# A change to a kernel

A Trainium2 kernel in raw Bass. Each change is traced through the code before it is run; then its result is given, and at the end why.

## The inputs

From the reference program:

~~~python
D_MODEL = 1024
BATCH = 1
SEQ = 256
DEPTH = 1
DEC_BATCH = 8
DEC_SEQ = 1
PAST_LEN = 2048
PAGE_SIZE = 128
MIX_W = D_MODEL
CONV_W = MIX_W // 2
CONV_GROUPS = 4
CONV_K = 3
RET_W = MIX_W // 2
RET_HEADS = 4
RET_HD = RET_W // RET_HEADS
RET_CHUNK = 128
ROPE_BASE = 10000.0
PROJ_W = 3 * CONV_W + 4 * RET_W
N_EXPERTS = 32
TOP_K = 4
D_FF = D_MODEL
SWIGLU_LIMIT = 7.0
SWIGLU_ALPHA = 1.702
EXPERT_BLOCK = 128
RMS_EPS = 1e-6
GN_EPS = 1e-5
kernel_name = "hymba_conv_retention_moe_step"
_drawn_inputs = setup_inputs
def setup_inputs(seed: int = 0) -> dict:
    key = jax.random.key(seed)
    ks = jax.random.split(key, 20)
    f32 = jnp.float32
    nrm = lambda k, s, sc: jax.random.normal(k, s, f32) * sc
    return {
        "x_prompt": nrm(ks[0], (BATCH, SEQ, D_MODEL), 1.0),
        "x_sample": nrm(ks[1], (DEC_BATCH, DEC_SEQ, D_MODEL), 1.0),
        "state_conv": nrm(ks[2], (DEPTH, DEC_BATCH, CONV_K - 1, CONV_W), 1.0),
        "state_ret": nrm(ks[3], (DEPTH, DEC_BATCH, RET_HEADS, RET_HD, RET_HD), 0.5),
        "norm_mix": 1.0 + nrm(ks[4], (DEPTH, D_MODEL), 0.02),
        "w_in": nrm(ks[5], (DEPTH, D_MODEL, PROJ_W), D_MODEL ** -0.5),
        "conv_w": nrm(ks[6], (DEPTH, CONV_K, CONV_W), CONV_K ** -0.5),
        "ret_norm": 1.0 + nrm(ks[7], (DEPTH, RET_W), 0.02),
        "w_out": nrm(ks[8], (DEPTH, MIX_W, D_MODEL), MIX_W ** -0.5),
        "norm_ffn": 1.0 + nrm(ks[9], (DEPTH, D_MODEL), 0.02),
        "w_router": nrm(ks[10], (DEPTH, D_MODEL, N_EXPERTS), D_MODEL ** -0.5),
        "b_router": nrm(ks[11], (DEPTH, N_EXPERTS), 0.01),
        "w_up": nrm(ks[12], (DEPTH, N_EXPERTS, D_MODEL, 2 * D_FF), D_MODEL ** -0.5),
        "b_up": nrm(ks[13], (DEPTH, N_EXPERTS, 2 * D_FF), 0.01),
        "w_down": nrm(ks[14], (DEPTH, N_EXPERTS, D_FF, D_MODEL), D_FF ** -0.5),
        "b_down": nrm(ks[15], (DEPTH, N_EXPERTS, D_MODEL), 0.01),
        "norm_final": 1.0 + nrm(ks[16], (D_MODEL,), 0.02),
    }
def setup_inputs(seed=0):
    import zlib
    import numpy as np
    out = dict(_drawn_inputs(seed))
    spreads = {}
    factors = {'ret_norm': 4.154, 'b_router': 2.799, 'b_up': 8.0, 'b_down': 22.117, 'norm_final': 8.176}
    for name, (base, spread) in spreads.items():
        noise = np.random.default_rng([zlib.crc32(name.encode()), seed]).standard_normal(out[name].shape)
        drawn = base * np.exp(spread * noise) if base else spread * noise
        out[name] = __import__('jax').numpy.asarray(drawn.astype(out[name].dtype))
    for name, factor in factors.items():
        out[name] = (out[name] * factor).astype(out[name].dtype)
    return out
~~~

## The kernel

This version passes the check below. Parts that the changes do not touch are left out, as marked.

~~~python
from contextlib import ExitStack
import concourse.bass as bass
from concourse import mybir
F32 = mybir.dt.float32
BF16 = mybir.dt.bfloat16
I32 = mybir.dt.int32
U32 = mybir.dt.uint32
ALU = mybir.AluOpType
ACT = mybir.ActivationFunctionType
AX = mybir.AxisListType
P = 128
D = 1024
SEQ = 256
NS = 8
T = SEQ + NS
CT = 3
CONV_W = 512
HEADS = 4
HD = 128
CHUNK = 128
PROJ = 7 * 512
E = 32
TOP = 4
FF = 1024
KT = D // P
CAP = 64
OVER = -(-T // CAP)
# ... lines 28 to 31 left out
W = 256
UC = 4
DC = 2
CPR = UC + DC
FIRST = CPR
RING = 9
TOK = [(0, 128), (128, 128), (256, NS)]
XC, GB, GC, Q, K, V, G = range(7)
ORDER = [K, Q, V, GC, XC, G, GB]
def hybrid_layer(nc, x_prompt, x_sample, state_conv, state_ret, norm_mix, w_in, conv_w, ret_norm, w_out,
                 norm_ffn, w_router, b_router, w_up, b_up, w_down, b_down, norm_final,
# ... lines 43 to 50 stand in the diff
                return ctx.enter_context(nc.sbuf_tensor(name, shape, dt))
            return sb
# ... lines 53 to 60 stand in the diff
        x_tok = sb("x_tok", [P, CT, D])
        h_tok = sb("h_tok", [P, CT, D])
        vec = sb("vec", [P, 104])
        pick = sb("pick", [P, CT, CAP])
        pick_b = sb("pick_b", [P, CT, CAP], BF16)
# ... lines 66 to 68 left out
        bias_up = sb("bias_up", [P, E, 2, KT])
        counts = sb("counts", [P, E], I32)
        most = sb("most", [P, 1], I32)
        bank = top.enter_context(nc.psum_tensor("bank", [P, 8, 512], F32))
        xn = ring_b[:, 2, 0:CT * D].rearrange("p (c d) -> p c d", c=CT)
# ... lines 74 to 76 left out
        landed = [sem(f"landed{s}") for s in range(RING)]
        slots_in = sem("slots_in")
        pick_ready = sem("pick_ready")
        out_done = sem("out_done")
        stream = [("u", 0, j) for j in range(UC)]
        for n in range(1, E):
# ... lines 83 to 93 stand in the diff
            def carve(pair, *shape):
                size = int(np.prod(shape))
                view = ring_b[:, pair, carved[pair]:carved[pair] + size]
                carved[pair] += size
                if len(shape) == 2:
                    return view.rearrange("p (a b) -> p a b", a=shape[0])
                return view.rearrange("p (a b c) -> p a b c", a=shape[0], b=shape[1])
            w_ring = ring_b[:, 2, :].rearrange("p (s k w) -> p s k w", s=2, k=KT)
            xnt = carve(0, KT, T)
            kr = carve(0, HEADS, T)
            rope = carve(0, 2, T)
# ... lines 105 to 116 stand in the diff
            u_pad = sb("u_pad", [P, HEADS, SEQ + 2])
            packed = sb("packed", [P, 3, NS * HEADS])
            u_s = sb("u_s", [P, HEADS, NS])
            k_tok = sb("k_tok", [P, 2, HEADS, HD])
            small = sb("small", [P, 16])
            state = ring_a[:, 5, :].rearrange("p (d e) -> p d e", e=HD)
            outer = ring_a[:, 4, :].rearrange("p (d e) -> p d e", e=HD)
# ... lines 124 to 126 left out
            v_part = h_tok[:, 1, 64:64 + HD]
            o_part = h_tok[:, 1, 192:192 + HD]
# ... lines 129 to 135 stand in the diff
            UPPER, MEAN, ONES, DECAY = 0, 1, 2, 3
            TOKEN_BANK = ((2, 3, 4), (5, 6, 4))
            decay = square[:, DECAY:DECAY + HEADS, :]
# ... lines 139 to 141 left out
            rows_in = sem("rows_in")
# ... lines 143 to 149 left out
            x_scaled = sem("x_scaled")
            rows_t = sem("rows_t")
            vec_ready = sem("vec_ready")
            xnt_psum = sem("xnt_psum")
# ... lines 154 to 187 left out
            lg_psum = sem("lg_psum")
# ... lines 189 to 203 left out
            lg_copied = sem("lg_copied")
            scale_ready = sem("scale_ready")
# ... lines 206 to 212 stand in the diff
            idxf = rt[:, 228:228 + CT * TOP].rearrange("p (c k) -> p c k", c=CT)
            gsum = rt[:, 252:252 + CT]
            mask = rt[:, 256:256 + CT * E].rearrange("p (c e) -> p c e", c=CT)
            ONEH = CT * TOP * E
            onehot = qr[:, :, :].rearrange("p h n -> p (h n)")[:, 0:ONEH].rearrange("p (c k e) -> p c k e", c=CT, k=TOP)
            prod = vt[:, :, :].rearrange("p h n -> p (h n)")[:, 0:ONEH].rearrange("p (c k e) -> p c k e", c=CT, k=TOP)
            idx8 = sb("idx8", [P, CT, 8], U32)
            b_up_sb = ring_a[0:E, 3, 0:2 * FF]
# ... lines 221 to 225 left out
            def mix_src(j):
                if j < 2 * len(ORDER):
                    at = ORDER[j // 2] * 512 + j % 2 * W
                    return w_in_v[:, :, at:at + W]
                j -= 2 * len(ORDER)
                return w_out_v[:, :, j * W:(j + 1) * W]
            def store_states(sp):
# ... lines 233 to 237 left out
                sp.dma_start(conv_prompt[0, 0], nc_rows[0:2, :]).then_inc(out_done, 16)
                sp.dma_start(conv_sample[0, :, 1, :], nc_rows[2:2 + NS, :]).then_inc(out_done, 16)
            @block.sync
            def _(sp):
                sp.dma_start(x_tok[:, 0, :], x_prompt[0, 0:P]).then_inc(x_in[0], 16)
                sp.dma_start(ident[:], c_square[:, 0, :]).then_inc(ident_in, 16)
# ... lines 244 to 246 left out
                sp.dma_start(rows[0:8, :], norm_mix.rearrange("a (k p) -> (a k) p", p=P)).then_inc(rows_in, 16)
                sp.dma_start(rows[8:12, :], ret_norm.rearrange("a (k p) -> (a k) p", p=P)).then_inc(rows_in, 16)
# ... lines 249 to 255 stand in the diff
                sp.dma_start(zeta[:], c_xi[:, HEADS, 0:HEADS]).then_inc(const_in, 16)
                sp.dma_start(route[:], c_route).then_inc(const_in, 16)
# ... lines 258 to 263 left out
                sp.dma_start(b_up_sb, b_up[0]).then_inc(bu_in, 16)
                sp.dma_start(conv_sample[0, :, 0, :], state_conv[0, :, 1, :]).then_inc(out_done, 16)
                for j in range(2, 2 * len(ORDER) + 4):
# ... lines 267 to 271 left out
                    if j >= 5:
# ... lines 273 to 279 left out
                        if j % 2 and k < 5:
                            sp.dma_start(ring_a[:, k, :], chunk_src(stream[k])).then_inc(landed[k], 16)
# ... lines 282 to 287 stand in the diff
                pool.memset(x_tok[:, 2, :], 0.0).then_inc(x_zero, 1)
                pool.memset(minus_half[:], -0.5).then_inc(g_chain, 1)
# ... lines 290 to 296 left out
                def scale(summed, at):
                    for c, (t0, n) in enumerate(TOK):
                        pool.wait_ge(summed, c + 1)
                        root(small[0:n, at + 3 + c:at + 4 + c], small[0:n, at + c:at + c + 1], RMS_EPS, n).then_inc(scale_ready, 1)
# ... lines 301 to 307 left out
            def _(pe):
                def turn(out, in_, n):
                    return pe.transpose(out, in_, ident[0:n, 0:n])
                pe.wait_ge(ident_in, 16)
                for k in range(KT):
                    for c, (t0, n) in enumerate(TOK):
                        if k == 0:
                            pe.wait_ge(x_scaled, c + 1)
# ... lines 316 to 323 stand in the diff
                        mm = turn(bank[:, k, t0:t0 + n], h_tok[0:n, c, k * P:(k + 1) * P], n)
                    mm.then_inc(xnt_psum, 1)
                def project(j):
                    for m in range(4):
                        i = 4 * j + m
                        slot = i // 2 % 2
                        if m % 2 == 0:
                            pe.wait_ge(win[slot], 16 * (i // 4 + 1))
# ... lines 332 to 337 left out
                        for k in range(KT):
                            mm = pe.matmul(bank[:, i % 4, 0:T], w_ring[:, slot, k, m % 2 * P:(m % 2 + 1) * P],
                                           xnt[:, k, :], start=(k == 0), stop=(k == KT - 1))
# ... lines 341 to 345 left out
                pe.wait_ge(const_in, 16 * 5)
                pe.wait_ge(xnt_ready, KT)
# ... lines 348 to 355 stand in the diff
                pe.wait_ge(k_rot, 1)
                pe.wait_ge(proj_out, 12)
                pe.wait_ge(q_rot, 1)
                pe.wait_ge(s_packed, 3)
                for a in range(3):
                    mm = turn(bank[0:HEADS * NS, 7, a * HD:(a + 1) * HD], packed[:, a, :], P)
                mm.then_inc(s_tok_psum, 1)
                pe.wait_ge(bu_ready, 1)
                for b, (src, c) in enumerate(((kr, 0), (kr, 1), (vt, 0), (vt, 1))):
                    if b == 3:
                        pe.wait_ge(s_tok, 1)
                    for h in range(HEADS):
                        mm = turn(bank[:, 4 + b, h * HD:(h + 1) * HD], src[:, h, c * P:(c + 1) * P], P)
# ... lines 369 to 371 left out
                for c in range(2):
                    for h in range(HEADS):
                        at = slice(c * CHUNK, (c + 1) * CHUNK)
                        mm = pe.matmul(bank[:, 6 + c, h * P:(h + 1) * P], kr[:, h, at], qr[:, h, at],
# ... lines 376 to 379 left out
                for c in range(2):
                    for h in range(HEADS):
                        mm = pe.matmul(bank[:, 6 + c, h * P:(h + 1) * P], k_tok[:, c, h, :], v_tok[:, c, h, :],
# ... lines 383 to 404 left out
                for h in range(HEADS):
                    pe.matmul(bank[:, 4 + h, 0:T], square[:, MEAN, :], tmp[:, h, :],
                              start=True, stop=True).then_inc(mean_psum, 1)
                next(last)
                for h in range(HEADS):
                    pe.wait_ge(dev_ready, h + 1)
                    pe.matmul(bank[:, 4 + h, 0:T], square[:, MEAN, :], vt[:, h, :],
# ... lines 412 to 414 left out
                for m in range(4):
                    mm = turn(bank[0:2 + NS, 4, m * P:(m + 1) * P], nc_t[:, m, :], P)
# ... lines 417 to 420 left out
                def by_token(m):
# ... lines 422 to 425 left out
                    for c, (t0, n) in enumerate(TOK):
                        turn(bank[0:n, TOKEN_BANK[m // 4][c], (m % 4) * P:(m % 4 + 1) * P], xnt[:, m, t0:t0 + n],
# ... lines 428 to 430 left out
                    pe.matmul(bank[0:E, 7, 0:T], w_rt[:, m, :], xnt[:, m, :], start=(m == 0),
                              stop=(m == KT - 1)).then_inc(lg_psum, 1)
                for m in range(KT):
                    slot = m // 2 % 2
                    if m % 2 == 0:
                        pe.wait_ge(win[slot], 16 * (len(ORDER) + m // 4 + 1))
# ... lines 437 to 440 left out
                    for k in (4, 5, 6, 7, 0, 1, 2, 3):
                        for c, (t0, n) in enumerate(TOK) if k == 0 else ():
                            pe.matmul(bank[:, m % 2, t0:t0 + n], x_tok[0:n, c, m * P:(m + 1) * P], ident[0:n, 0:n],
# ... lines 444 to 449 left out
                        mm = pe.matmul(bank[:, m % 2, 0:T], w_ring[:, slot, k, m % 2 * P:(m % 2 + 1) * P],
# ... lines 451 to 454 left out
                by_token(KT - 1)
                pe.wait_ge(lg_copied, 1)
                for c, (t0, n) in enumerate(TOK):
                    mm = turn(bank[0:n, 0, c * E:(c + 1) * E], lg_rows[:, t0:t0 + n], E)
                mm.then_inc(lg_psum, 1)
# ... lines 460 to 462 left out
                pe.matmul(bank[:, 3, 0:CT * E], square[:, UPPER, :], flat, start=True, stop=False)
                for b in range(1, CT):
                    mm = pe.matmul(bank[:, 3, b * E:CT * E], square[:, ONES, :], flat[:, 0:(CT - b) * E],
                                   start=False, stop=(b == CT - 1))
                mm.then_inc(rank_psum, 1)
                for c in range(CT):
                    mm = pe.matmul(bank[:, 4, 0:E], square[:, ONES, :], mask[:, c, :],
# ... lines 470 to 472 left out
            def _(act):
# ... lines 474 to 478 left out
                for c, (t0, n) in enumerate(TOK):
                    act.wait_ge(x_in[c], 16)
                    if c:
                        act.wait_ge(ssq_done, c)
# ... lines 483 to 490 stand in the diff
                    act.wait_ge(xnt_psum, k + 1)
                    nc.scalar.activation(xnt[:, k, :], bank[:, k, 0:T], ACT.Copy,
                                         scale=vec[:, k:k + 1]).then_inc(xnt_ready, 1)
                def out(j, dst, fn=ACT.Copy):
# ... lines 495 to 497 left out
                out(0, kr)
                act.wait_ge(bu_psum, 1)
                nc.scalar.activation(bias_up[:].rearrange("p e h j -> p (h j) e"),
                                     bank[:, 6, :].rearrange("p (j e) -> p j e", e=E), ACT.Copy).then_inc(bu_ready, 1)
                out(1, qr)
                out(2, vt)
                act.wait_ge(s_tok_psum, 1)
                nc.scalar.activation(sample32, bank[0:HEADS * NS, 7, 0:3 * HD].rearrange("p (a d) -> p a d", a=3),
                                     ACT.Copy).then_inc(s_tok, 1)
# ... lines 507 to 510 left out
                for b, dst in ((0, k_tok), (1, k_tok), (2, v_tok), (3, v_tok)):
                    act.wait_ge(kv_tok_psum, b + 1)
                    for h in range(HEADS):
                        ins = nc.scalar.activation(dst[:, b % 2, h, :], bank[:, 4 + b, h * HD:(h + 1) * HD], ACT.Copy,
# ... lines 515 to 518 left out
                for c in range(2):
                    act.wait_ge(o_psum, c + 1)
                    nc.scalar.activation(tmp[:, :, c * P:(c + 1) * P],
                                         bank[:, 4 + c, :].rearrange("p (h n) -> p h n", h=HEADS),
                                         ACT.Copy).then_inc(o_ready, 1)
# ... lines 524 to 532 left out
                nc.scalar.activation(nc_rows, bank[0:2 + NS, 4, :], ACT.Copy).then_inc(ncv_rows, 1)
                def squares(half):
                    for c, (t0, n) in enumerate(TOK):
                        act.wait_ge(ht_psum1, 3 * (4 * half + 3) + c + 1)
                        i = CT * half + c
                        if i:
                            act.wait_ge(ssq2, i)
                        at = (6, 9)[half] + c
                        nc.scalar.activation(junk[0:n, 0:2, :], bank[0:n, TOKEN_BANK[half][c], :]
                                             .rearrange("p (a b) -> p a b", a=2), ACT.Square, scale=D ** -0.5,
                                             accum_out=small[0:n, at:at + 1]).then_inc(ssq2, 1)
                for m in range(KT):
                    act.wait_ge(wo_psum, m + 1)
                    nc.scalar.activation(xnt[:, m, :], bank[:, m % 2, 0:T], ACT.Copy).then_inc(wo_out, 1)
# ... lines 547 to 550 left out
                act.wait_ge(lg_psum, KT)
                nc.scalar.activation(lg_rows, bank[0:E, 7, 0:T], ACT.Copy).then_inc(lg_copied, 1)
# ... lines 553 to 556 left out
                for c, (t0, n) in enumerate(TOK):
                    act.wait_ge(h_ready, CT + c + 1)
                    if c == 0:
                        act.wait_ge(wo_psum, KT)
                    nc.scalar.activation(xn[0:n, c, :], h_tok[0:n, c, :], ACT.Copy,
# ... lines 562 to 567 left out
            def _(dve):
# ... lines 569 to 604 left out
                tt(q_xi, qr[:, :, CHUNK:2 * CHUNK], xi[:], ALU.mult).then_inc(q_rot, 1)
# ... lines 606 to 667 left out
                for h in range(HEADS):
                    ts(sg[:, h, :], sg[:, h, :], vec[:, 8 + h:9 + h], None, ALU.mult).then_inc(v_chain, 1)
# ... lines 670 to 691 left out
                for half in range(2):
                    for c, (t0, n) in enumerate(TOK):
                        dve.wait_ge(ht_psum1, 3 * (4 * half + 3) + c + 1)
                        dve.wait_ge(ssq2, CT * half + c + 1)
                        nc.vector.tensor_copy(h_tok[0:n, c, half * 512:(half + 1) * 512],
                                              bank[0:n, TOKEN_BANK[half][c], :]).then_inc(h_ready, 1)
                dve.wait_ge(scale_ready, CT + 1)
                dve.wait_ge(lg_psum, KT + 1)
# ... lines 700 to 709 left out
                tt(gate, top, top8[:, :, 0:1].broadcast_to([P, CT, TOP]), ALU.subtract).then_inc(top_ready, 1)
# ... lines 711 to 728 left out
                tt(pick[:], slots[:, 0:CAP].rearrange("p (a s) -> p a s", a=1).broadcast_to([P, CT, CAP]),
                   rankm[:, :, 0:1].broadcast_to([P, CT, CAP]), ALU.is_equal).then_inc(pick_ready, 1)
# ... lines 731 to 735 left out
                link(nc.vector.tensor_reduce(most[:], counts[:], AX.X, ALU.max))
                link(tt(prod.rearrange("p c k e -> p (c k) e"), onehot.rearrange("p c k e -> p (c k) e"),
                        gate.rearrange("p c (k a) -> p (c k) a", a=1).broadcast_to(each), ALU.mult))
                link(nc.vector.tensor_reduce(gates[:], prod.rearrange("p c k e -> p c e k"), AX.X, ALU.add))
        with ExitStack() as ph:
            sb = make(ph)
            xg = sb("xg", [P, 512])
            xs = sb("xs", [P, 2, KT, CAP])
            h_rows = sb("h_rows", [P, FF])
            hb = sb("hb", [P, 2, KT, CAP])
            sig = sb("sig", [P, KT, CAP])
            av = sb("av", [P, KT, CAP])
# ... lines 748 to 752 left out
            b_down_sb = g_fin[0:E, :]
            rest = [ring_b[:, 2, CT * D:4 * FF], h_rows[:], ring_b[:, 2, CT * D:4 * FF]]
            st = sb("st", [P, 16])
            weighted = [h_rows[:, 0:512], h_rows[:, 512:1024], xg[0:NS, :]]
            rest_ready = [sem(f"rest_ready{c}") for c in range(CT)]
            second = [sem(f"second{c}") for c in range(CT)]
            split_done = sem("split_done")
            mm_done = sem("mm_done")
            xg_psum = sem("xg_psum")
# ... lines 762 to 784 left out
            bd_in = sem("bd_in")
            gf_in = sem("gf_in")
            last_in = [sem(f"last_in{p}") for p in range(2)]
# ... lines 788 to 797 left out
            stored = sem("stored")
            block = ph.enter_context(nc.Block())
# ... lines 800 to 815 stand in the diff
                k = eng.alloc_register(f"rounds_{eng.engine.name}")
                eng.reg_mov(k, 0)
                with eng.If(greatest > CAP):
                    with eng.Fori(1, OVER) as r:
                        if at_round is not None:
                            at_round(r)
                        with eng.Fori(0, E) as e:
                            count = eng.value_load(counts[0:1, bass.ds(e, 1)], min_val=0, max_val=T)
                            with eng.If(count > r * CAP):
                                body(e, eng.snap(k, min_val=0, max_val=E * OVER))
                                eng.reg_add(k, k, 1)
                    if after is not None:
                        after(eng.snap(k, min_val=0, max_val=E * OVER))
# ... lines 829 to 855 stand in the diff
                    sp.wait_ge(fin_rows, c + 1)
                    sp.dma_start(y_prompt[0, c * P:(c + 1) * P, :], h_tok[:, c, :]).then_inc(stored, 16)
# ... lines 858 to 861 left out
                sp.wait_ge(out_done, 16 * 3)
# ... lines 863 to 878 left out
            def _(pe):
                def gather(n):
# ... lines 881 to 889 left out
                    else:
                        if isinstance(n, int) and n == 2:
                            pe.wait_ge(split_done, CT)
                        parts = [(pick_b[:, c, :], xn_p[:, c, a, :]) for c in range(2) for a in range(3)]
                        parts.append((pick_b[0:64 + NS, 2, :], xn_s[0:64 + NS, :]))
                    for i, (marks, rows) in enumerate(parts):
                        for half in range(2):
                            mm = pe.matmul(bank[half * CAP:(half + 1) * CAP, X, :], marks, rows[:, half * 512:(half + 1) * 512],
                                           start=(i == 0), stop=(i == len(parts) - 1))
                    mm.then_inc(xg_psum, 1)
# ... lines 900 to 907 stand in the diff
                    pe.wait_ge(xs_ready, gathered)
                    if not (isinstance(n, int) and n == 0):
                        pe.wait_ge(spread_copied, n)
                    for c, (t0, m) in enumerate(TOK):
                        mm = pe.transpose(bank[:, X, t0:t0 + m], gated_pick[0:m, c, :], ident[0:m, 0:m])
                    mm.then_inc(spread_psum, 1)
                def up(n, j, src):
# ... lines 915 to 921 stand in the diff
                def turn_h(n):
                    pe.wait_ge(h_copied, 2 * n + 2)
                    if not (isinstance(n, int) and n == 0):
                        pe.wait_ge(biased, n)
                    for j in range(KT):
                        mm = pe.transpose(bank[:, HT + j // 4, j % 4 * P:(j % 4 + 1) * P], h_rows[:, j * P:(j + 1) * P],
                                          ident[:])
                    mm.then_inc(ht_psum, 1)
                def down(i, src):
                    for k in range(2):
                        for half in range(2):
                            mm = pe.matmul(bank[half * CAP:(half + 1) * CAP, Y, :], av[:, 2 * i + k, :],
                                           src[:, k * D + half * 512:k * D + (half + 1) * 512],
                                           start=(i == 0 and k == 0), stop=(i == KT // 2 - 1 and k == 1))
                    return mm
                def part(s, j):
                    return ring(s)[:, j % 2 * 2 * FF:(j % 2 + 1) * 2 * FF]
                def combine(n, c):
# ... lines 940 to 958 left out
                    for half in range(2):
                        at = slice(half * CAP, (half + 1) * CAP)
                        mm = pe.matmul(bank[0:m, at_bank + half, :], spread[at, n % 2 if isinstance(n, int) else 0, t0:t0 + m],
                                       y_rows[at, :], start=True, stop=True)
                    mm.then_inc(comb_psum, 1)
                def down_last(p, j, src):
                    for half in range(2):
                        mm = pe.matmul(bank[half * CAP:(half + 1) * CAP, YL[p], 0:256], av[:, j, :],
                                       src[:, j * 512 + half * 256:j * 512 + (half + 1) * 256],
                                       start=(j == 0), stop=(j == KT - 1))
                    return mm
                def combine_last(p, c):
# ... lines 971 to 976 left out
                    for half in range(2):
                        at = slice(half * CAP, (half + 1) * CAP)
                        mm = pe.matmul(bank[0:m, CL[i % 2] + half, 0:256], spread[at, (E - 1) % 2, t0:t0 + m],
                                       y_rows[at, p * 256:(p + 1) * 256], start=True, stop=True)
                    mm.then_inc(comb_psum, 1)
                def bias(c):
                    t0, m = TOK[c]
                    if c == 0:
                        pe.wait_ge(gt_ready, 1)
                        pe.wait_ge(bd_in, 16)
                    else:
                        pe.wait_ge(comb_added, c)
                    for half in range(2):
                        mm = pe.matmul(bank[0:m, C + half, :], gt[:, t0:t0 + m], b_down_sb[:, half * 512:(half + 1) * 512],
                                       start=True, stop=True)
                    mm.then_inc(comb_psum, 1)
                def ups(n):
                    pe.wait_ge(xs_ready, n + 1)
                    if n:
                        pe.wait_ge(h_copied, 2 * n)
# ... lines 997 to 1003 stand in the diff
                        if j == 0 and n == 1:
# ... lines 1005 to 1011 left out
                        if j == 2 and n == 0:
                            for c, (t0, m) in enumerate(TOK):
                                mm = pe.transpose(bank[0:E, C, t0:t0 + m], gates[0:m, c, :], ident[0:m, 0:m])
# ... lines 1015 to 1020 left out
                def downs(n):
                    pe.wait_ge(act_ready, n + 1)
                    if n:
                        pe.wait_ge(y_copied, n)
# ... lines 1025 to 1031 stand in the diff
                        if i == 0 and n < E - 1:
                            turn_h(n + 1)
                def downs_last():
                    pe.wait_ge(act_ready, E)
# ... lines 1036 to 1042 stand in the diff
                            mm = down_last(p, j, ring(s))
                            if j == KT - 1:
                                mm.then_inc(mm_done, 1)
# ... lines 1046 to 1063 left out
                def overflow(e, k):
# ... lines 1065 to 1069 left out
                    for j in range(UC):
                        pe.wait_ge(landed[j], k * 16 + landings(j) + 16)
                        up(n, 2 * j, part(j, 0))
                        up(n, 2 * j + 1, part(j, 1)).then_inc(mm_done, 1)
                    turn_h(n)
                    pe.wait_ge(act_ready, n + 1)
                    for i in range(DC):
                        pe.wait_ge(landed[UC + i], k * 16 + landings(UC + i) + 16)
                        down(2 * i, part(UC + i, 0))
                        down(2 * i + 1, part(UC + i, 1)).then_inc(mm_done, 1)
# ... lines 1080 to 1083 left out
            def _(act):
                def gather_out(n):
                    act.wait_ge(xg_psum, n + 1)
                    if not (isinstance(n, int) and n == 0):
                        act.wait_ge(xt_psum, n)
                    nc.scalar.activation(xg[:], bank[:, X, :], ACT.Copy).then_inc(xg_copied, 1)
                def spread_out(n):
# ... lines 1091 to 1093 left out
                    nc.scalar.activation(spread[:, n % 2 if isinstance(n, int) else 0, :], bank[:, X, 0:T],
                                         ACT.Copy).then_inc(spread_copied, 1)
                def h_out(n):
                    act.wait_ge(mm_done, ups_done(n))
# ... lines 1098 to 1104 stand in the diff
                    if not (isinstance(n, int) and n == 0):
                        act.wait_ge(act_ready, n)
                    nc.scalar.activation(sig[:], hb[:, 0], ACT.Sigmoid, scale=ALPHA).then_inc(sig_ready, 1)
                def y_out(n):
                    act.wait_ge(mm_done, downs_done(n))
                    act.wait_ge(comb_psum, CT + CT * n if isinstance(n, int) else 2 * CT + CT * n)
                    nc.scalar.activation(y_rows[:], bank[:, Y, :], ACT.Copy).then_inc(y_copied, 1)
                def y_out_last(p):
                    act.wait_ge(mm_done, place["d", E - 1, p] + 1)
                    if p == 0:
                        act.wait_ge(comb_psum, CT * E)
                    nc.scalar.activation(y_rows[:, p * 256:(p + 1) * 256], bank[:, YL[p], 0:256],
                                         ACT.Copy).then_inc(y_copied, 1)
# ... lines 1118 to 1122 left out
                def second_piece(c):
                    n = TOK[c][1]
                    act.wait_ge(rest_ready[c], 1)
                    nc.scalar.activation(piece(c, 1)[0:n], rest[c][0:n], ACT.Copy).then_inc(second[c], 1)
# ... lines 1127 to 1130 left out
                for n in range(E):
# ... lines 1132 to 1137 left out
                    if n == 0:
                        act.wait_ge(gt_psum, 1)
                        nc.scalar.activation(gt[:], bank[0:E, C, 0:T], ACT.Copy).then_inc(gt_ready, 1)
# ... lines 1141 to 1186 left out
            def _(dve):
                tt, ts, stt = nc.vector.tensor_tensor, nc.vector.tensor_scalar, nc.vector.scalar_tensor_tensor
                def at(e):
                    return slice(e, e + 1) if isinstance(e, int) else bass.ds(e, 1)
                def mark(n, e):
                    dve.wait_ge(xg_psum, n)
                    marks = pick if isinstance(n, int) and n < 2 else pick_b
                    tt(marks[:], slots[:, 0:CAP].rearrange("p (a s) -> p a s", a=1).broadcast_to([P, CT, CAP]),
                       rankm[:, :, e].broadcast_to([P, CT, CAP]), ALU.is_equal).then_inc(pick_ready, 1)
# ... lines 1196 to 1203 left out
                def x_out(n):
                    dve.wait_ge(xt_psum, n + 1)
                    if not (isinstance(n, int) and n < 2):
                        dve.wait_ge(mm_done, ups_done(n - 2) if isinstance(n, int) else LAST)
# ... lines 1208 to 1222 left out
                def activate(n, used):
# ... lines 1224 to 1229 left out
                    if used is not None:
                        dve.wait_ge(mm_done, used)
# ... lines 1232 to 1240 left out
                def remainder(c):
                    n = TOK[c][1]
                    if c == 2:
                        dve.wait_ge(split_done, 1)
                    tt(rest[c][0:n], xn[0:n, c, :], piece(c, 0)[0:n], ALU.subtract).then_inc(rest_ready[c], 1)
                def third_piece(c):
# ... lines 1247 to 1249 left out
                    tt(piece(c, 2)[0:n], rest[c][0:n], piece(c, 1)[0:n], ALU.subtract).then_inc(split_done, 1)
# ... lines 1251 to 1293 left out
                def next_ranks(r):
                    ts(rankm[:], rankm[:], -float(CAP), None, ALU.add).then_inc(ranks_moved, 1)
# ... lines 1296 to 1321 left out
def shape_constants():
# ... lines 1323 to 1332 left out
    xi = np.zeros((P, HEADS + 1, CHUNK), f)
# ... lines 1334 to 1337 left out
    half = HD // 2
    inv = (f(10000.0) ** (-np.arange(half, dtype=f) / f(half))).astype(f)
    at = np.concatenate([np.arange(SEQ), np.full(NS, 2048)]).astype(f)
# ... lines 1341 to 1358 left out
def build(nc, inputs):
# ... lines 1360 to 1362 left out
    for name, a in [(n, inputs[n]) for n in _INS] + list(consts.items()):
        a = np.ascontiguousarray(a)
        arrays[f"in_{name}"] = a
        args.append(nc.dram_tensor(f"in_{name}", a.shape, mybir.dt.from_np(a.dtype), kind="ExternalInput").ap())
# ... lines 1367 to 1376 left out
~~~

## The check

Each version is built for the chip and then run in the instruction-level simulator with its race detector on. The run must end, and the outputs must be finite and agree with the reference within bounds. A version can fail by a data race, a semaphore race, a deadlock, NaN or inf, wrong values, a read of memory that it has not written, or a refusal by the build. The simulator fills memory that was never written with NaN and refuses most reads of bytes that still belong to an earlier tile. The race detector takes semaphore waits and drains, with what follows from them, as order. Queue order serves between TensorE's matmuls and transposes, except in the row-tile case below; on another engine it does not order a compute instruction's write after an earlier compute instruction's read, whatever the distance. It also counts as data races, when nothing orders them, two engines on one PSUM bank and 32-partition quadrant, reads included; two matmuls from different row tiles of one tiling mode into one bank and quadrant; and two Pool instructions in which different Q7 cores both read or both write the same 16 partitions, the cores being counted from each operand's start partition. A wait on an engine's compute instruction covers its earlier compute instructions. Most reads of SBUF or PSUM bytes last written under another tensor's name are refused, padding included.

## Change 1, to the kernel above

~~~diff
--- before.py
+++ after.py
@@ -43,8 +43,8 @@
                  c_square, c_rope, c_xi, c_route, c_slots, gammas,
                  y_prompt, y_sample, conv_prompt, ret_prompt, conv_sample, ret_sample):
     import numpy as np
-    w_up_v = w_up[0].rearrange("e (c p k) n -> e c p (k n)", p=P, k=2)
-    w_down_v = w_down[0].rearrange("e (c p k) n -> e c p (k n)", p=P, k=4)
+    w_up_v = w_up[0].rearrange("e (c p k) n -> e c p (k n)", p=P, k=4)
+    w_down_v = w_down[0].rearrange("e (p k) n -> e p (k n)", p=P)
     with ExitStack() as top:
         def make(ctx):
             def sb(name, shape, dt=F32):
@@ -53,8 +53,8 @@
         def sem(name):
             return top.enter_context(nc.semaphore(name))
         sb = make(top)
-        ring_a = sb("ring_a", [P, FIRST, 4 * FF])
-        ring_b = sb("ring_b", [P, RING - FIRST, 4 * FF])
+        ring_all = sb("ring_all", [P, RING, 4 * FF])
+        ring_a, ring_b = ring_all[:, 0:FIRST, :], ring_all[:, FIRST:RING, :]
         ident = sb("ident", [P, P])
         slots = sb("slots", [P, P])
         minus_half = sb("minus_half", [P, 1])
@@ -83,11 +83,27 @@
             stream += [("u", n, j) for j in range(UC)] + [("d", n - 1, i) for i in range(DC)]
         stream += [("d", E - 1, i) for i in range(DC)]
         place = {chunk: s for s, chunk in enumerate(stream)}
+        LAST = len(stream)
+        paired = [s for s in range(RING + 1, LAST - 2, 2)]
+        def slot(s):
+            return s if s < RING else 0 if s == RING else 1 + (s - RING - 1) % (RING - 1)
+        uses, arrival = [0] * RING, []
+        for s in range(LAST):
+            if s - 1 in paired:
+                arrival.append(arrival[-1])
+            else:
+                uses[slot(s)] += 1
+                arrival.append((slot(s), 16 * uses[slot(s)]))
+        def chunk_rows(kind, e, j, n):
+            if kind == "u":
+                return w_up_v[e, j // 2][:, j % 2 * 4 * FF:(j % 2 + n) * 4 * FF]
+            return w_down_v[e][:, j * 4 * FF:(j + n) * 4 * FF]
         def chunk_src(chunk):
-            kind, e, j = chunk
-            return w_up_v[e, j] if kind == "u" else w_down_v[e, j]
+            return chunk_rows(*chunk, 1)
+        def pair_src(chunk):
+            return chunk_rows(*chunk, 2)
         def last_src(p, c):
-            return w_down[0, E - 1, c * 4 * P:(c + 1) * 4 * P, p * 512:(p + 1) * 512].rearrange("(p k) n -> p k n", k=4)
+            return w_down[0, E - 1].rearrange("(p k) n -> p k n", k=KT)[:, 4 * c:4 * c + 4, p * 512:(p + 1) * 512]
         with ExitStack() as ph:
             sb = make(ph)
             carved = [0, 0]
@@ -105,12 +121,12 @@
             w_rt = carve(0, KT, E)
             mix_in = carve(1, KT, T)
             v_tok = carve(1, 2, HEADS, HD)
-            square = carve(1, 7, P)
+            xi = carve(1, HEADS, CHUNK)
+            square = sb("square", [P, 7, P])
             qr = sb("qr", [P, HEADS, T])
             vt = sb("vt", [P, HEADS, T])
             sg = sb("sg", [P, HEADS, T])
             tmp = sb("tmp", [P, HEADS, T])
-            xi = sb("xi", [P, HEADS, CHUNK])
             zeta = sb("zeta", [P, HEADS])
             route = sb("route", [P, E + CT + 33])
             rows = sb("rows", [P, P])
@@ -129,7 +145,7 @@
             scores = h_tok[:, 2, :].rearrange("p (c h n) -> p c h n", c=2, h=HEADS)
             q_xi = h_tok[:, 0, 512:1024].rearrange("p (h n) -> p h n", h=HEADS)
             state1 = h_tok[:, 1, 512:1024].rearrange("p (h n) -> p h n", h=HEADS)
-            g_pairs = k_tok[0:4, 0, 0:2, :].rearrange("p h e -> p (h e)")
+            g_rows = k_tok[0:2, 0, :, :].rearrange("p h e -> p (h e)")
             nc_t = sb("nc_t", [P, HEADS, 2 + NS])
             nc_rows = v_tok[0:2 + NS, 0, :, :].rearrange("p h e -> p (h e)")
             b_rt = sb("b_rt", [P, E])
@@ -206,7 +222,7 @@
             eps_ready = sem("eps_ready")
             state1_out = sem("state1_out")
             state_out = sem("state_out")
-            rt = kr[:, :, :].rearrange("p h n -> p (h n)")
+            rt = qr[:, :, :].rearrange("p h n -> p (h n)")[:, CT * TOP * E:]
             logit = rt[:, 0:CT * E].rearrange("p (c e) -> p c e", c=CT)
             top8 = rt[:, 96:96 + CT * 8].rearrange("p (c e) -> p c e", c=CT)
             gate = rt[:, 216:216 + CT * TOP].rearrange("p (c k) -> p c k", c=CT)
@@ -249,7 +265,7 @@
                 sp.dma_start(rows[12:24, :], conv_w[0].rearrange("j (m p) -> (j m) p", p=P)).then_inc(rows_in, 16)
                 sp.dma_start(rows[24:88, :], state_conv[0].rearrange("b j (m p) -> (b j m) p", p=P)).then_inc(rows_in, 16)
                 sp.dma_start(rows[88:96, :], norm_ffn.rearrange("a (k p) -> (a k) p", p=P)).then_inc(rows_in, 16)
-                sp.dma_start(g_pairs, norm_ffn[0].rearrange("(c n) -> c n", c=4)).then_inc(rows_in, 16)
+                sp.dma_start(g_rows, norm_ffn[0].rearrange("(c n) -> c n", c=2)).then_inc(rows_in, 16)
                 sp.dma_start(square[:], c_square[:, 1:8, :]).then_inc(const_in, 16)
                 sp.dma_start(rope[:], c_rope).then_inc(const_in, 16)
                 sp.dma_start(xi[:], c_xi[:, 0:HEADS, :]).then_inc(const_in, 16)
@@ -282,6 +298,10 @@
                         elif j == 16:
                             sp.wait_ge(state_out, 16)
                             sp.dma_start(ring_a[:, 5, :], chunk_src(stream[5])).then_inc(landed[5], 16)
+                sp.wait_ge(lg_psum, KT)
+                sp.wait_ge(out_done, 16 * 3)
+                for s in range(FIRST, RING - 1):
+                    sp.dma_start(ring_b[:, s - FIRST, :], chunk_src(stream[s])).then_inc(landed[s], 16)
                 sp.wait_ge(state1_out, 16)
             @block.gpsimd
             def _(pool):
@@ -316,8 +336,8 @@
                         if k == 0 and c == 1:
                             pe.wait_ge(rows_in, 16 * 6)
                             turn(bank[:, 7, 0:96], rows[0:96, :], 96)
-                            for pair in range(2):
-                                mm = turn(bank[:, 7, 96 + 4 * pair:100 + 4 * pair], g_pairs[:, pair:2 * P - 1 + pair:2], 4)
+                            for k in range(4):
+                                mm = turn(bank[:, 7, 96 + 2 * k:98 + 2 * k], g_rows[:, k:4 * P - 3 + k:4], 2)
                             mm.then_inc(rows_t, 1)
                         if k == 7 and c == 0:
                             pe.wait_ge(vec_ready, 1)
@@ -348,8 +368,8 @@
                 run(0)
                 pe.wait_ge(bu_in, 16)
                 for j in range(2 * FF // P):
-                    at = j // 4 * 4 * P + j % 4
-                    mm = turn(bank[:, 6, j * E:(j + 1) * E], b_up_sb[:, at:at + 4 * P - 3:4], E)
+                    at = j // KT * FF + j % KT
+                    mm = turn(bank[:, 6, j * E:(j + 1) * E], b_up_sb[:, at:at + KT * P - KT + 1:KT], E)
                 mm.then_inc(bu_psum, 1)
                 run(1)
                 run(2)
@@ -483,8 +503,8 @@
                     nc.scalar.activation(junk[0:n], x_tok[0:n, c, :].rearrange("p (a b) -> p a b", a=4), ACT.Square,
                                          scale=D ** -0.5, accum_out=small[0:n, c:c + 1]).then_inc(ssq_done, 1)
                 act.wait_ge(rows_t, 1)
-                nc.scalar.activation(vec[:, 96:104].rearrange("p (c k) -> p k c", k=2),
-                                     bank[:, 7, 96:104].rearrange("p (k c) -> p k c", k=2), ACT.Copy)
+                nc.scalar.activation(vec[:, 96:104].rearrange("p (c k) -> p k c", k=4),
+                                     bank[:, 7, 96:104].rearrange("p (k c) -> p k c", k=4), ACT.Copy)
                 nc.scalar.activation(vec[:, 0:96], bank[:, 7, 0:96], ACT.Copy).then_inc(vec_ready, 1)
                 act.wait_ge(vec_ready, 1)
                 for k in range(KT):
@@ -800,16 +820,17 @@
             H, Y, X, HT, C = 0, 2, 3, 4, 6
             YL, CL = (Y, H), (C, HT)
             SUMS = CT * (E + 2)
-            LAST = E * CPR
             def ring(s):
-                r = s % RING
-                return ring_a[:, r, :] if r < FIRST else ring_b[:, r - FIRST, :]
+                return ring_all[:, slot(s), :]
+            def arrived(s):
+                r, count = arrival[s]
+                return landed[r], count
             def ups_done(n):
                 return place["u", n, UC - 1] + 1 if isinstance(n, int) else LAST + UC + (n - E) * CPR
             def downs_done(n):
                 return place["d", n, DC - 1] + 1 if isinstance(n, int) else LAST + CPR + (n - E) * CPR
             def landings(r):
-                return 16 * len(range(r, LAST, RING))
+                return 16 * uses[r]
             def greatest_load(eng):
                 return eng.value_load(most[0:1, 0:1], min_val=0, max_val=T)
             def each_overflow(eng, greatest, body, at_round=None, after=None):
@@ -829,27 +850,29 @@
                 return eng.snap(k, min_val=0, max_val=E * OVER)
             @block.sync
             def _(sp):
-                for s in range(FIRST, LAST):
-                    if s >= RING:
-                        sp.wait_ge(mm_done, s - RING + 1)
-                    if s >= LAST - 2:
-                        for c in range(2):
-                            sp.dma_start(ring(s)[:, c * 2 * FF:(c + 1) * 2 * FF].rearrange("p (k n) -> p k n", k=4),
-                                         last_src(s - LAST + 2, c)).then_inc(landed[s % RING] if c == 0 else last_in[s - LAST + 2], 16)
-                        continue
-                    if s == RING - 1:
-                        sp.wait_ge(xg_psum, 2)
-                        sp.wait_ge(split_done, CT)
-                    sp.dma_start(ring(s), chunk_src(stream[s])).then_inc(landed[s % RING], 16)
-                    if s == FIRST:
-                        sp.dma_start(b_down_sb, b_down[0]).then_inc(bd_in, 16)
+                sp.dma_start(b_down_sb, b_down[0]).then_inc(bd_in, 16)
+                sp.wait_ge(mm_done, 1)
+                sp.dma_start(ring(RING), chunk_src(stream[RING])).then_inc(landed[0], 16)
+                sp.wait_ge(xg_psum, 2)
+                sp.wait_ge(split_done, CT)
+                sp.dma_start(ring(RING - 1), chunk_src(stream[RING - 1])).then_inc(landed[RING - 1], 16)
+                for s in paired:
+                    r = slot(s)
+                    sp.wait_ge(mm_done, r + 2 if s < 2 * RING else s - RING + 3)
+                    sp.dma_start(ring_all[:, r:r + 2, :].rearrange("p a n -> p (a n)"), pair_src(stream[s])).then_inc(landed[r], 16)
                     if s == 2 * RING:
                         sp.dma_start(g_fin[:], norm_final.rearrange("(a d) -> a d", a=1)
                                      .partition_broadcast(P)[:, 0, :]).then_inc(gf_in, 16)
+                for p in range(2):
+                    s = LAST - 2 + p
+                    sp.wait_ge(mm_done, s - RING + 2)
+                    for c in range(2):
+                        sp.dma_start(ring(s)[:, c * 2 * FF:(c + 1) * 2 * FF].rearrange("p (k n) -> p k n", k=4),
+                                     last_src(p, c)).then_inc(last_in[p] if c else landed[slot(s)], 16)
                 def overflow(e, k):
                     sp.wait_ge(mm_done, k * CPR + LAST)
                     for j in range(CPR):
-                        sp.dma_start(ring(j), w_up_v[e, j] if j < UC else w_down_v[e, j - UC]).then_inc(landed[j], 16)
+                        sp.dma_start(ring(j), chunk_rows("u", e, j, 1) if j < UC else chunk_rows("d", e, j - UC, 1)).then_inc(landed[j], 16)
                 each_overflow(sp, greatest_load(sp), overflow)
                 for c in range(2):
                     sp.wait_ge(fin_ready, c + 1)
@@ -900,8 +923,7 @@
                 def turn_x(n):
                     pe.wait_ge(xg_copied, n + 1)
                     for j in range(4):
-                        at = j // 2 * 2 * P + j % 2
-                        mm = pe.transpose(bank[:, X, j * P:(j + 1) * P], xg[:, at:at + 2 * P - 1:2], ident[:])
+                        mm = pe.transpose(bank[:, X, j * P:(j + 1) * P], xg[:, j:j + 4 * P - 3:4], ident[:])
                     mm.then_inc(xt_psum, 1)
                 def turn_marks(n, gathered):
                     pe.wait_ge(marks_gated, n + 1)
@@ -915,7 +937,7 @@
                     x = xs[:, n % 2 if isinstance(n, int) else 0, j, :]
                     for b in range(2):
                         for half in range(2):
-                            mm = pe.matmul(bank[half * CAP:(half + 1) * CAP, H + b, :].rearrange("q (k p) -> q p k", k=4), x,
+                            mm = pe.matmul(bank[half * CAP:(half + 1) * CAP, H + b, :].rearrange("q (k p) -> q p k", k=KT), x,
                                            src[:, half * FF + b * 512:half * FF + (b + 1) * 512],
                                            start=(j == 0), stop=(j == KT - 1))
                     return mm
@@ -997,7 +1019,7 @@
                     for j in range(KT):
                         s = place["u", n, j // 2]
                         if j % 2 == 0:
-                            pe.wait_ge(landed[s % RING], 16 * (s // RING + 1))
+                            pe.wait_ge(*arrived(s))
                         mm = up(n, j, part(s, j))
                         if j % 2:
                             mm.then_inc(mm_done, 1)
@@ -1025,7 +1047,7 @@
                     for i in range(KT // 2):
                         s = place["d", n, i // 2]
                         if i % 2 == 0:
-                            pe.wait_ge(landed[s % RING], 16 * (s // RING + 1))
+                            pe.wait_ge(*arrived(s))
                         mm = down(i, part(s, i))
                         if i % 2:
                             mm.then_inc(mm_done, 1)
@@ -1036,7 +1058,7 @@
                     pe.wait_ge(y_copied, E - 1)
                     for p in range(2):
                         s = place["d", E - 1, p]
-                        pe.wait_ge(landed[s % RING], 16 * (s // RING + 1))
+                        pe.wait_ge(*arrived(s))
                         for j in range(KT):
                             if j == KT // 2:
                                 pe.wait_ge(last_in[p], 16)
@@ -1098,7 +1120,8 @@
                     if not (isinstance(n, int) and n == 0):
                         act.wait_ge(ht_psum, n)
                     for b in range(2):
-                        nc.scalar.activation(h_rows[:, b * 512:(b + 1) * 512], bank[:, H + b, :],
+                        nc.scalar.activation(h_rows[:].rearrange("q (j b p) -> q b j p", j=KT, b=2)[:, b],
+                                             bank[:, H + b, :].rearrange("q (j p) -> q j p", j=KT),
                                              ACT.Copy).then_inc(h_copied, 1)
                 def sigmoid(n):
                     act.wait_ge(clamped, n + 1)
~~~

### Trace

1. Hunks in order.
- `w_up_v` gets k=4 and `w_down_v` becomes "(p k) n": the contraction row layout changes.
- `ring_a` and `ring_b` become views of one tensor `ring_all`.
- `slot`, `paired`, `arrival`, `chunk_rows`, `pair_src` and `last_src` give a new ring schedule.
- `square` leaves `carve(1)` for its own tensor, and `xi` moves into `carve(1)`.
- `g_pairs` [4,256] becomes `g_rows` [2,512]. `rt` moves from `kr` to the tail of `qr`.
- The first phase's SP queue gains chunk loads 6 and 7, after `lg_psum` and `out_done` waits.
- PE's norm_ffn transposes into bank 7 are looped with `for k in range(4)`.
- `b_up_sb` columns step by KT, and the ACT copy of `vec[:, 96:104]` uses k=4.
- The second phase's SP stream uses pairs, and PE waits use `arrived(s)`.
- `turn_x` steps by 4, `up` writes with k=KT, and `h_out` scatters into `h_rows`.

2. Ring schedule. LAST = 32*6 = 192, and `paired` is 10, 12, ..., 188. Slots: 9→0, 10→1, 12→3, 14→5, 16→7, 18→1. The stream is u0 at 0-3, u1 at 4-7, d0 at 8-9, u2 at 10-13, d1 at 14-15, so each pair begins on an even j within one kind. For "u", j=0 or 2 gives columns 0 to 8*FF of one c. For "d", j=0 gives all 8*FF. The shapes match two ring rows.

3. Can a pair overwrite a chunk still in use? s=10 waits `r + 2` = 3, so chunks 0-2 are done and slots 1-2 are free. s=16 waits 9, which covers chunks 7 and 8. s=18 waits 12, which covers 10 and 11. s=188 goes to slot 3 and waits 182, which covers 180 and 181. s=190 goes to slot 5 and waits 183 (its predecessor is 182); s=191 goes to slot 6 and waits 184 (predecessor 183). Each count closes the overwrite question.

4. Are the landing counts right? A pair increments only `landed[r]` of its first slot, and `arrival` repeats the first's (slot, count) for the second. s=11 waits on `landed[1]` at 32: one load of chunk 1 plus the pair. s=191 is not in `paired` and 190 is not either, so it counts a use of slot 6, which matches `landed[slot(s)]` for c=0. The overflow base `16 * uses[r]` agrees.

5. Carve space. Pair 1 holds `mix_in` 8*264 = 2112, `v_tok` 1024 and `xi` 512, or 3648 of 4096 elements. `square` grows a separate tensor by 3584 bytes while `xi` releases 2048. This is small growth, and the full total cannot be formed from the printed lines. The shown `rt` fields reach 256+96 = 352 within 1056-384 = 672.

6. Strided operands. `b_up_sb` start `j//8*1024 + j%8` at j=15 is 1031, and the exclusive end is 1031+1017 = 2048, inside the 2*FF row. `turn_x` at j=3 ends at 3+509 = 512, inside `xg`. The `g_rows` slice for 3 ends at 512. Bank 7 columns 96+2k to 98+2k cover 96 to 104. The bounds hold.

7. The norm_ffn loop. Around it stand `for k in range(KT):` and `for c, (t0, n) in enumerate(TOK):`. Under `if k == 0 and c == 1:` the new line is `for k in range(4):`, where the old variable was `pair`. Does this disturb the outer trip? Python has one `k` in that function, so after the inner loop k is 3, and only the next outer trip resets it.

8. Run by hand. k=0, c=0: waits `x_scaled` 1 and writes bank 0 columns 0:128. k=0, c=1: waits `x_scaled` 2, emits the row transposes, and leaves k=3. The line `turn(bank[:, k, t0:t0 + n], h_tok[0:n, c, k * P:(k + 1) * P], n)` then writes bank 3 columns 128:256. c=2: k is still 3, so `if k == 0` is false and `pe.wait_ge(x_scaled, 3)` is never emitted. The transpose reads `h_tok[0:8, 2, 384:512]` and writes bank 3 columns 256:264. `xnt_psum` then becomes 1.

9. Does a later trip write bank 0's missing columns before their reader? k=1 to 7 write banks 1 to 7 only; k=3 merely rewrites bank 3. ACT waits `xnt_psum, k + 1` and for k=0 reads `bank[:, k, 0:T]`, which is bank 0 columns 0:264. Columns 128:264 have no writer in this kernel before that read. The Trainium skill says PSUM keeps whatever an earlier kernel left, so nothing initialises them; in the simulator they are NaN and unwritten. This holds on every schedule.

10. Is the missing `x_scaled` 3 supplied elsewhere? Trip k=1 has no such wait, and PE's `rows_in` wait concerns DMAs into other tiles. `vec_ready` at k=7 comes after the reads and comes from ACT. So the c=2 transposes of `h_tok` are unordered with the third scaling. If they run ahead, the bytes are also not yet written; if they run behind, only the race remains. The scaling writer's body is left out, but `x_scaled` is its signal.

11. Remaining places. The `vec` copy's (k c) order matches bank columns 96+2k+c and lands at 96+4c+k, which is row c*512 + 4p + k, consistent with `w_up` k=4. `h_out` splits each bank as (j p) and puts it at `(j b p)`: `up` places FF column p*8+k, with p running over 64 values per b, at k*64+p, so each `h_rows` block of 128 holds one residue, matching `w_down` "(p k)". No fault arises there.

12. Weighing. The shadowed `k` causes both faults. The unordered `h_tok` read for c=2 is a race on every schedule, and it becomes an unwritten read when PE runs ahead of the third scaling, which is likely since PE has only a few transposes left after `x_scaled` 2. The ACT read of bank 0 columns 128:264 is a certain unwritten read. The forecast is failure by reading memory that was never written, with a data race as the nearest rival.

Verdict before the run: it reads memory that it has not written, or goes out of bounds (chance of passing: 2 in 100).

### Result

The version failed with a data race.

~~~text
RaceCondition: Single-core race (core 0)
WRITE(h_tok) without proper synchronization with prior op READ(h_tok) which is PE instruction #8, but this WRITE is only synchronized with PE instructions through #0.
Prior Instruction I-165 :  PE Matmult out=[dt.float32@bank_set+1792:[[4096, 128], [1, 8]]] in=[dt.float32@ident_set:[[128, 8], [1, 8]], dt.float32@h_tok_set+2432:[[3072, 8], [1, 128]]] start_tensor_calc=True stop_tensor_calc=True is_transpose=True tile_size=(32, 128) tile_position=(0, 0)  update:S[xnt_psum]++1
Current Instruction I-889 : DVE TensorScalarPtr wait:S[scale_ready]>=3 out=[dt.float32@h_tok_set+2048:[[3072, 8], [1, 1024]]] in=[dt.float32@x_tok_set+2048:[[3072, 8], [1, 1024]], dt.float32@small_set+5:[[16, 8], [1, 1]]] op0=AluOpType.mult reverse0=False op1=AluOpType.bypass reverse1=False apply_transpose=False is_tensor_scalar_addr=False is_scalar_tensor_tensor=False is_tensor_tensor_scan=False negate_second_output=False  update:S[x_scaled]++1
~~~

## Trying a fix

Steps 7, 8 and 10 found this fault: the new `for k in range(4):` leaves k at 3, so `pe.wait_ge(x_scaled, 3)` is never emitted. I-165 is the c=2 transpose of `h_tok` at 2048+384 = 2432, carrying `xnt_psum`; I-889 is the DVE write of `h_tok` at 2048 that signals `x_scaled`. The repair needs an own loop name.

~~~diff
--- before.py
+++ after.py
@@ -337,6 +337,6 @@
                             pe.wait_ge(rows_in, 16 * 6)
                             turn(bank[:, 7, 0:96], rows[0:96, :], 96)
-                            for k in range(4):
-                                mm = turn(bank[:, 7, 96 + 2 * k:98 + 2 * k], g_rows[:, k:4 * P - 3 + k:4], 2)
+                            for r in range(4):
+                                mm = turn(bank[:, 7, 96 + 2 * r:98 + 2 * r], g_rows[:, r:4 * P - 3 + r:4], 2)
                             mm.then_inc(rows_t, 1)
                         if k == 7 and c == 0:
~~~

With `r` as the inner name, k stays 0 through c=1 and c=2, so bank 0 gets columns 128:264 and the wait for `x_scaled` 3 is emitted before the c=2 transpose. The patch adds no instruction kind, space or count of its own. The remaining risk is a second fault hidden behind this early one: the early chunk loads into `ring_b`, the moved `rt` and `xi`, or the pair waits. Passing is more likely than not. Chance of passing: 66 in 100.

The patched version passed the check.

The pass confirms the rename: the wait for `x_scaled` 3 and the writes to bank 0 are back. The patch cures the fault and gives up nothing, neither an overlap nor a part of the change. The wait it restores is the one the kernel had before, so no order is added beyond that. The run was made in the simulator, not on a chip, and the change's other hunks passed only together; no run tested one alone.

## Why change 1 failed

The check takes semaphore waits and drains as order between engines, and that rule decides the case. Before the change the inner loop's variable was `pair`, so the outer `k` kept its value and every guard on it held.

A chip would be harmed: the engines run independently, so the transpose can read bytes of `h_tok` that the third scaling has not yet written, and bank 0 columns 128 to 263 would keep what PSUM held before.

The trace in hindsight. Steps 7 to 10 found the shadowed variable, the missing wait and the misplaced banks. Step 12 went wrong in ranking them: it called the ACT read of bank 0 a certain unwritten read, forecast that report, and put the race second. The order of events was not followed. ACT reads `bank[:, k, 0:T]` only after `act.wait_ge(xnt_psum, k + 1)`, and the increment for that comes from the c=2 transpose itself. That transpose already makes the unordered access, so the read half of the reported pair comes before the ACT read can start. The printed code does not show whether the scaling's write does too, but the run reported that write first.

Step 12 itself called the race present on every schedule, yet also called an early, unwritten read of `h_tok` likely. The run did not stop at that read; why it was not refused is not shown. The unwritten read of bank 0 was not reported by either run, and the patched version has neither fault. The ring counts in steps 2 to 4 recount correctly.

To carry over. When a loop is added inside another in a kernel builder, check that it does not rebind a variable whose old value is still needed in the outer body, whether for the guard of a wait, a bank index, an operand's slice or anything else. If a dropped wait and an unwritten read follow from it, trace which access is executed first.
